# A change to a kernel

A Trainium2 kernel in raw Bass. Each change is traced through the code before it is run; then its result is given, and at the end why.

## The inputs

From the reference program:

~~~python
D_MODEL = 1024
BATCH = 1
SEQ = 256
DEPTH = 4
N_MIXERS = 3
N_A = (DEPTH + 2) // 3
N_B = (DEPTH + 1) // 3
N_C = DEPTH // 3
N_HEADS = 16
HEAD_DIM = D_MODEL // N_HEADS
D_FF = ((8 * D_MODEL // 3 + 127) // 128) * 128
ROPE_THETA = 500000.0
ROT_DIM = HEAD_DIM // 4
Q_BLOCK = 128
EPS = 1e-6
NEG = -1e30
MOBA_BLOCK = 256
MOBA_TOPK = 3
MOBA_Q_CHUNK = 32
MLA_Q_RANK = 384
MLA_KV_RANK = 256
MLA_NOPE = 64
MLA_ROPE = 32
MLA_V = 64
MLA_IN = MLA_Q_RANK + MLA_KV_RANK + MLA_ROPE
DEPTH_2 = 2
H_A = 4
DH_A = 64
W_A = H_A * 2 * DH_A
ROPE_THETA_2 = 10000.0
H_B = 8
N_B_2 = 64
W_B = H_B * N_B_2
R_W = 64
R_A = 64
R_G = 160
RWKV_LN_EPS = 64e-5
H_C = 4
DK_C = 128
DV_C = 128
W_C = H_C * DK_C
HGRN_CHUNK = 32
D_FF_2 = 2816
N_MOD = 9
P_A = 3 * W_A
P_B = 3 * W_B + R_W + R_A + R_G
P_C = 4 * W_C
P_G = 3 * D_MODEL
P_TOTAL = P_A + P_B + P_C + P_G
_drawn_inputs = setup_inputs
def setup_inputs(seed=0):
    out = dict(first_inputs(seed))
    for name, value in second_inputs(seed + 1).items():
        if name != "x":
            out[name + "_2"] = value
    return out
def setup_inputs(seed=0):
    import zlib
    import numpy as np
    out = dict(_drawn_inputs(seed))
    spreads = {}
    factors = {'norm_ffn1': 3.247,
     'norm_ffn2': 3.848,
     'mla_q_norm': 8.0,
     'mla_kv_norm': 8.0,
     'final_norm': 2.759,
     'norm_w_2': 6.021,
     'qk_norm_w_2': 22.105,
     'lambda_qk_2': 5.908,
     'subln_w_2': 200.0,
     'rwkv_w2_2': 4.087,
     'rwkv_a0_2': 8.0,
     'rwkv_k_k_2': 200.0,
     'rwkv_k_a_2': 4.399,
     'rwkv_ln_w_2': 200.0,
     'rwkv_ln_b_2': 200.0,
     'hgrn_lower_bounds_2': 8.0,
     'hgrn_norm_w_2': 37.126}
    for name, (base, spread) in spreads.items():
        noise = np.random.default_rng([zlib.crc32(name.encode()), seed]).standard_normal(out[name].shape)
        drawn = base * np.exp(spread * noise) if base else spread * noise
        out[name] = __import__('jax').numpy.asarray(drawn.astype(out[name].dtype))
    for name, factor in factors.items():
        out[name] = (out[name] * factor).astype(out[name].dtype)
    return out
~~~

## The kernel

This version passes the check below. Parts that the changes do not touch are left out, as marked.

~~~python
import math
from contextlib import ExitStack
import numpy as np
import concourse.bass as bass
from concourse import mybir
F32 = mybir.dt.float32
F32R = mybir.dt.float32r
I32 = mybir.dt.int32
ALU = mybir.AluOpType
ACT = mybir.ActivationFunctionType
AX = mybir.AxisListType
P = 128
D = 1024
KC = D // P
SEQ = 256
NT = SEQ // P
# ... lines 17 to 44 left out
BC = W_B // P
# ... lines 46 to 49 left out
VEC_2 = {}
# ... lines 51 to 54 left out
    VEC_2[_name] = _row
# ... lines 56 to 68 left out
    def half(self, per, add=0):
# ... lines 70 to 83 left out
    def at(self, layer, name, k=0):
        return self.sem, layer * len(self.order) + self.first[name] + k
    def next(self, name):
        assert self.order[self.raised % len(self.order)] == name, (name, self.raised)
        self.raised += 1
        return self.sem, 1
# ... lines 90 to 93 left out
        self.even = 0
# ... lines 95 to 103 left out
        self.lin = 0
# ... lines 105 to 133 left out
def program(nc, A, out):
    ctx = ExitStack()
    with ctx:
# ... lines 137 to 140 left out
        bank = [ctx.enter_context(nc.psum_tensor(f"bank{i}", [P, 512], F32)) for i in range(8)]
        proj_ps = bank[0:2]
        turn_ps = bank[2]
        down_ps = bank[3:7]
        aux_ps = bank[7]
# ... lines 146 to 152 left out
        oT = [o_all[:, i * BC:(i + 1) * BC, :] for i in range(2)]
# ... lines 154 to 208 left out
        vec = sb("vec", [P, 5, P])
# ... lines 210 to 252 left out
        modrow = sb("modrow", [P, 3, D])
# ... lines 254 to 275 left out
        headsum = sb("headsum", [P, P])
# ... lines 277 to 286 left out
        rw_r, rw_k, rw_v_, rw_a = (view(BC, SEQ) for _ in range(4))
        rw_kk, rw_p, rw_t0, rw_t1, rw_t2 = (view(BC, SEQ) for _ in range(5))
        rw_xwa, rw_xg1, rw_xg2 = view(SEQ), view(SEQ), view(SEQ)
# ... lines 290 to 338 left out
        ev_even, ev_odd = sem("ev_even"), sem("ev_odd")
# ... lines 340 to 350 left out
        ln_ev = sem("ln_ev")
# ... lines 352 to 367 left out
        rw_v = Events(sem("rwkv_vector"), ("kk_sq", 1), ("rk", 1), ("expo", 1), ("scaled", 1),
                      ("mats", 16), ("xt", 4), ("x", 4 * LV), ("un0", 1), ("state_c", 1), ("un1", 1),
                      ("ln_ss", 1), ("ln", 1), ("out", 1))
        rw_pe = Events(sem("rwkv_tensor"), ("lora", 1), ("kk_ss", 1), ("vtok", 1), ("bonus", 1), ("kb_turn", 1),
# ... lines 372 to 375 left out
        inv_copied = Events(sem("inverse_copied"), ("copy", 4 * (LV - 1)))
        rw_act = Events(sem("rwkv_scalar"), ("lora_in", 1), ("lora_out", 1), ("kk_norm", 1), ("vtok_c", 1),
# ... lines 378 to 418 left out
        def _(pool):
# ... lines 420 to 535 left out
            for l in range(DEPTH_2):
# ... lines 537 to 547 left out
                for s in range(4 * LV):
# ... lines 549 to 551 left out
                    else:
                        pool.wait_ge(*rw_v.at(l, "mats", 8 * (u // 2) + 7))
# ... lines 554 to 556 left out
                pool.wait_ge(*rw_v.at(l, "ln_ss"))
# ... lines 558 to 562 left out
        def _(sp):
# ... lines 564 to 638 left out
            def linear(w, blocks):
                kc = w.shape[0] // P
                for lo, width in blocks:
                    st = Step(n.load)
                    room(st)
                    dst = wproj[st.odd][:, 0:kc * width].rearrange("p (c n) -> p c n", c=kc)
                    src = w.rearrange("(c p) n -> p c n", p=P)
                    mid = kc // 2
                    for a, b in ((0, mid), (mid, kc)):
                        sp.dma_start(dst[:, a:b], src[:, a:b, lo:lo + width]).then_inc(w_in[st.odd], DMA)
                    n.load += 1
# ... lines 650 to 672 left out
            def small_loads():
# ... lines 674 to 678 left out
                for l in range(DEPTH_2):
                    whole = 14 * P
                    row(1 + l, VEC_2["mu"], A["rwkv_mu_2"][l, 0:whole])
                    sp.dma_start(vec_row[VEC_2["mu"] + 14:VEC_2["mu"] + 15, 1 + l, 0:P_B - whole],
                                  A["rwkv_mu_2"][l:l + 1, whole:P_B]).then_inc(rest_in, DMA)
                    for name in ("w0", "a0", "k_k", "k_a", "ln_w", "ln_b"):
                        row(1 + l, VEC_2[name], A[f"rwkv_{name}_2"][l])
                    row(1 + l, VEC_2["r_k"], A["rwkv_r_k_2"][l].rearrange("h n -> (h n)"))
                    row(1 + l, VEC_2["subln"], A["subln_w_2"][l])
                    row(1 + l, VEC_2["hnorm"], A["hgrn_norm_w_2"][l])
                    for k in range(DEPTH_2):
                        row(1 + l, VEC_2[f"bound{k}"], A["hgrn_lower_bounds_2"][k])
                    row(1 + l, VEC_2["norm_w"], A["norm_w_2"][l].rearrange("a b -> (a b)"))
# ... lines 692 to 700 left out
            for l in range(DEPTH):
# ... lines 702 to 704 left out
                if l % 3 == 0:
                    more_heads(A["sb_w_qkv"][l // 3])
                    linear(A["sb_w_o"][l // 3], WO_BLOCKS)
                elif l % 3 == 1:
                    more_heads(A["moba_w_qkv"][l // 3])
                    linear(A["moba_w_o"][l // 3], WO_BLOCKS)
                else:
                    linear(A["mla_w_in"][l // 3], MLA_BLOCKS)
                    heads_mla(A["mla_w_uq"][l // 3], A["mla_w_ukv"][l // 3])
                    linear(A["mla_w_o"][l // 3], WO_BLOCKS)
                ffn(*gate_up_1("ffn2_w_gate_up", l), A["ffn2_w_down"][l], True,
                    gate_up_1("ffn1_w_gate_up", l + 1) if l < DEPTH - 1 else gate_up_2(0, 0))
            for l in range(DEPTH_2):
                ffn(*gate_up_2(l, 0), A["ffn_w_down_2"][l, 0], False)
# ... lines 719 to 725 stand in the diff
                        gate_block(l, 4 * i + 2 * h, w, P_A + P_B + P_C + i * D + lo)
                        gate_block(l, 4 * i + 2 * h + 1, A[name][l], lo)
                for h, (lo, width) in enumerate(WO_BLOCKS):
                    gate_block(l, 12 + h, A["w_out_2"][l], lo)
                ffn(*gate_up_2(l, 1), A["ffn_w_down_2"][l, 1], True, gate_up_2(l + 1, 0) if l < DEPTH_2 - 1 else None)
        @block.tensor
        def _(pe):
            n = Counts()
            def turn(kc, at_col=0):
                for g in range((kc + 1) // 2):
                    if g % 2 == 0:
                        ps, done, copied, k = turn_ps, tr_even, ev_even, n.even
                        n.even += 1
                    else:
                        ps, done, copied, k = aux_ps, tr_odd, ev_odd, n.odd
# ... lines 741 to 743 left out
                    for c in range(2 * g, min(2 * g + 2, kc)):
                        for t in range(NT):
                            at = ((c - 2 * g) * NT + t) * P
                            cols = slice(at_col + c * P, at_col + (c + 1) * P)
                            last = nc.tensor.transpose(ps[:, at:at + P], tok[:, t, cols], ident[:, :])
                    last.then_inc(done, 1)
            def turned():
                pe.wait_ge(ev_even, n.even)
                if n.odd:
                    pe.wait_ge(ev_odd, n.odd)
            def turn_x(t, scaled):
# ... lines 755 to 757 left out
                elif n.hidden == 0:
# ... lines 759 to 762 left out
                for h in range(2):
                    for c in range(BC):
                        cols = slice((BC * h + c) * P, (BC * h + c + 1) * P)
                        last = nc.tensor.transpose(down_ps[2 * t + h][:, c * P:(c + 1) * P], src[:, t, cols],
# ... lines 767 to 890 left out
            def linear(src, kc, blocks, mid=None):
                turned()
                for lo, width in blocks:
                    w = Step(n.load)
                    rhs = wproj[w.odd][:, 0:kc * width].rearrange("p (c n) -> p c n", c=kc)
                    for t in range(NT):
                        if n.lin:
                            pe.wait_ge(ln_ev, 2 * n.lin - 1 + t)
                        project(w, t, src, rhs, kc, mid=mid if t == NT - 1 and (lo, width) == blocks[-1] else None)
                    n.loaded(1, 2)
                    n.lin += 1
            mod_ps = down_ps[3][:, 384:384 + MOD_COLS]
            def attend(kind, mid=None):
# ... lines 904 to 954 left out
                def turn_pair(i):
# ... lines 956 to 961 left out
                    if heads_cat:
                        for hd in range(2):
                            ps = (turn_ps, down_ps[2])[hd]
# ... lines 965 to 1145 left out
            def project_f(blocks, banks=proj_ps, free=False):
                for b, (lo, width) in enumerate(blocks):
                    w = Step(n.load)
                    slot = wproj[w.odd][:, 0:KC * width].rearrange("p (c n) -> p c n", c=KC)
                    for half in range(2):
                        if half == 0:
                            pe.wait_ge(w_in[w.odd], n.dmas(w, 2))
                        if not free:
                            pe.wait_ge(ln_ev, 2 * n.lin - 1 + half)
                        for q in range(2 * half, 2 * half + 2):
                            m = min(P, width - q * P)
                            if m <= 0:
                                continue
                            for c in range(KC):
                                last = nc.tensor.matmul(
                                    banks[half][0:m, (q % 2) * SEQ:(q % 2 + 1) * SEQ],
                                    slot[:, c, q * P:q * P + m], xT[:, c, :], start=(c == 0), stop=(c == KC - 1))
                        last.then_inc(proj_done, 1)
                    n.loaded(1, 2)
                    n.lin += 1
            def mod_sums(ps, columns=range(MOD_COLS)):
                if columns[0] == 0:
                    pe.wait_ge(mod_added, n.mod + 1)
                for j in columns:
                    last = nc.tensor.matmul(ps[:, j:j + 1], mod_acc[j // 2][:, j % 2 * P:(j % 2 + 1) * P], ones[:, 0:1],
# ... lines 1171 to 1174 left out
                elif columns[0] == 0:
                    last.then_inc(mod_begun, 1)
            def mod_row(l, k, half):
# ... lines 1178 to 1180 left out
                for c in range(BC):
                    at = (3 * k + 2) * KC + BC * half + c
                    last = nc.tensor.matmul(aux_ps[:, c * P:(c + 1) * P], modcol[:, l, at:at + 1].broadcast_to([P, P]),
                                            ident[:, :], start=True, stop=True)
                last.then_inc(rows_made, 1)
                n.rows += 1
            def token_rows(t, ps):
                w = Step(n.load)
                project(w, t, xT, wproj[w.odd][:, :].rearrange("p (c n) -> p c n", c=KC), KC, ps=ps)
                if t == NT - 1:
# ... lines 1191 to 1201 stand in the diff
                for c in range(BC):
                    dst, cols, g_ps = lora(c)
                    nc.tensor.matmul(down_ps[c // 2][:, dst], lora_w[0:64, 0, cols], rw_xwa[0:64], start=True,
                                     stop=True)
                    nc.tensor.matmul(down_ps[2 + c // 2][:, dst], lora_w[64:128, 0, cols], rw_xwa[64:128],
                                     start=True, stop=True)
                for c in range(BC):
                    dst, cols, g_ps = lora(c)
                    nc.tensor.matmul(g_ps[:, dst], lora_w[:, 1, cols], rw_xg1[:], start=(c % 2 == 0), stop=False,
                                     skip_group_check=True)
                for c in range(BC):
                    dst, cols, g_ps = lora(c)
# ... lines 1214 to 1222 stand in the diff
                def from_state(ps, c, which, start):
                    return nc.tensor.matmul(ps[:, c * P:(c + 1) * P], kr_in[:, c, which, :], state[:, c, :],
                                            start=start and c == 0, stop=not start, skip_group_check=True)
                def of_heads(ps, t, kind, by, start, stop, heads=range(8)):
                    for q in heads:
                        cols = slice(q * N_B, (q + 1) * N_B)
                        last = nc.tensor.matmul(ps[:, cols], mats(t, q)[:, kind], by[:, cols], start=start and q == 0, stop=stop,
                                                skip_group_check=True)
                    return last
                def inverse_times(t):
                    for q in range(8):
                        cols = slice(q * N_B, (q + 1) * N_B)
# ... lines 1235 to 1254 stand in the diff
                pe.wait_ge(*rw_v.at(l, "scaled"))
                for c in range(BC):
                    nc.tensor.transpose(down_ps[2][:, c * P:(c + 1) * P], k_end[:, c, :], ident[:, :])
                    last = nc.tensor.transpose(down_ps[3][:, c * P:(c + 1) * P], b_end[:, c, :], ident[:, :])
                last.then_inc(*rw_pe.next("kb_turn"))
                pe.wait_ge(*rw_act.at(l, "kb_c"))
                for k in range(16):
                    t, q = divmod(k, 8)
                    if k >= 4:
                        pe.wait_ge(*rw_v.at(l, "mats", k - 4))
                    c, base = q // 2, 64 * (q % 2)
                    ps = down_ps[q % 4][:, :].rearrange("p (a b n) -> p a b n", a=2, b=2)
                    rows = slice(base, base + 64)
                    for a, sources in enumerate(((kh, k1), (bh, b1))):
                        for blk, src in enumerate(sources):
                            lo = t * P + blk * BLK
                            last = nc.tensor.matmul(ps[:, a, :, blk * BLK:(blk + 1) * BLK],
                                                    src[rows, c, t * P:(t + 1) * P],
                                                    kr_all[rows, c, :, lo:lo + BLK], start=True, stop=True)
                    last.then_inc(*rw_pe.next("mat"))
                pe.wait_ge(*rw_v.at(l, "mats", 7))
                of_heads(turn_ps, 0, 0, v_tok[:, 0], True, True).then_inc(*rw_pe.next("w0"))
                token_rows(1, aux_ps)
                y_ps = (proj_ps[0], proj_ps[1], turn_ps, aux_ps)
                for u in range(4):
                    pe.wait_ge(*rw_v.at(l, "xt", u))
                    if u == 2:
                        pe.wait_ge(*rw_act.at(l, "wc0"))
                    if u == 3:
                        pe.wait_ge(ln_ev, 2 * n.lin)
                    for q in range(4):
                        last = nc.tensor.transpose(y_ps[u][:, q * P:(q + 1) * P], invT[u][:, q, :], ident[:, :])
                    last.then_inc(*rw_pe.next("x0"))
                def product_with_inverse(s):
                    i, u = divmod(s, 4)
                    if i:
                        pe.wait_ge(*inv_copied.at(l, "copy", s - 4))
                    else:
                        pe.wait_ge(*rw_act.at(l, "x0c", u))
# ... lines 1294 to 1298 left out
                def corrections(s):
                    i, u = divmod(s, 4)
                    pe.wait_ge(*rw_act.at(l, "yc", s))
                    if s >= 2:
                        pe.wait_ge(*rw_v.at(l, "x", s - 2))
# ... lines 1304 to 1307 left out
                def turn_inverse(s):
                    pe.wait_ge(*rw_v.at(l, "x", s))
                    if s >= 2:
                        pe.wait_ge(*inv_copied.at(l, "copy", s - 2))
# ... lines 1312 to 1323 left out
                pe.wait_ge(*rw_v.at(l, "x", 4 * (LV - 1) + 1))
                inverse_times(0)
                of_heads(turn_ps, 1, 0, v_tok[:, 1], True, False)
                pe.wait_ge(*rw_v.at(l, "un0"))
# ... lines 1328 to 1333 left out
                last.then_inc(*rw_pe.next("state"))
                of_heads(proj_ps[0], 0, 1, v_tok[:, 0], True, False)
                of_heads(proj_ps[0], 0, 3, u_neg, False, True, range(4))
                pe.wait_ge(*rw_v.at(l, "state_c"))
                for c in range(BC):
                    last = from_state(turn_ps, c, 0, False)
                last.then_inc(*rw_pe.next("w1"))
                of_heads(proj_ps[0], 0, 3, u_neg, False, True, range(4, 8)).then_inc(*rw_pe.next("o0"))
                for c in range(BC):
                    from_state(proj_ps[1], c, 1, True)
                pe.wait_ge(*rw_v.at(l, "x", 4 * (LV - 1) + 3))
                pe.wait_ge(*rw_act.at(l, "wc1"))
                inverse_times(1)
                of_heads(proj_ps[1], 1, 1, v_tok[:, 1], False, False)
                pe.wait_ge(*rw_v.at(l, "un1"))
                of_heads(proj_ps[1], 1, 3, u_neg, False, True).then_inc(*rw_pe.next("o1"))
            def split_linear(l, b, x, w_x, kc, mid=None):
# ... lines 1351 to 1368 left out
                pe.wait_ge(ln_ev, 2 * n.lin - 1)
# ... lines 1370 to 1372 left out
                pe.wait_ge(ln_ev, 2 * n.lin)
# ... lines 1374 to 1380 left out
            def hgrn(l):
                def values(i):
                    pe.wait_ge(*hg_acc.at(l, "acc", i))
                    if i == 0:
                        pe.wait_ge(ln_ev, 2 * n.lin)
# ... lines 1386 to 1399 left out
                for t in range(NT):
                    pe.wait_ge(*rw_act.at(l, f"oc{t}"))
# ... lines 1402 to 1409 left out
                pe.wait_ge(*rw_v.at(l, "ln"))
# ... lines 1411 to 1418 left out
                for i in range(n_lv):
# ... lines 1420 to 1423 left out
                    banks = down_ps[2:4] if i % 2 == 0 else down_ps[0:2]
# ... lines 1425 to 1488 left out
        def _(act):
# ... lines 1490 to 1506 left out
            def round_columns(f, w, src=None, parts=range(2)):
                src = wproj[w.odd] if src is None else src
                for half in parts:
                    act.wait_ge(f_in[f.odd][half], f.half(2 * DMA, 2 * DMA))
                    cols = slice(half * BC * 512, (half + 1) * BC * 512)
                    nc.scalar.copy(rounded(wproj_hi[w.odd][:, cols]), src[:, cols]).then_inc(cols_hi, 1)
            def round_pair(i, w, parts=range(2)):
                for half in parts:
                    act.wait_ge(pair_in[w.odd][half], i.half(3 * DMA, 3 * DMA))
                    cols = pair_half(half)
                    nc.scalar.copy(rounded(wproj_hi[w.odd][:, cols]), wproj[w.odd][:, cols]).then_inc(pair_hi, 1)
            def round_rows(f):
                act.wait_ge(d_in[f.odd], f.half(DMA, DMA))
                nc.scalar.copy(rounded(wdown_hi[f.odd][:]), wdown[f.odd][:]).then_inc(rows_rounded, 1)
# ... lines 1521 to 1534 left out
            def ffn(scaled, lead, ffn_next, final=False, besides={}, pairs_next=False):
                def step(k, st, w):
# ... lines 1537 to 1555 left out
                    nc.scalar.copy(rounded(actT_hi[st.odd][:, :]), turn_ps[:, :]).then_inc(ff_copied, 1)
# ... lines 1557 to 1581 left out
            def attend(kind):
                def evac(i, w, t):
# ... lines 1584 to 1587 left out
                    width = 448 if kind == "mla" else 384
# ... lines 1589 to 1591 left out
                    else:
                        nc.scalar.copy(pair_qkv(kind, i, n.pair)[:, t, 0:width],
                                       proj_ps[t][:, 0:width]).then_inc(at_ev, 1)
# ... lines 1595 to 1604 left out
                def softplus_tails(i, u):
# ... lines 1606 to 1613 left out
                    for hd in range(2):
                        nc.scalar.activation(soft[:, hd], soft[:, hd], ACT.Ln, bias=1.0).then_inc(sb_soft, 1)
                def weights(i, hd):
# ... lines 1617 to 1619 left out
                    for t in range(NT):
                        last = nc.scalar.activation(score[:, hd, t], score[:, hd, t], ACT.Exp,
                                                    bias=negmax[:, hd, t:t + 1],
# ... lines 1623 to 1627 left out
                def copy_pt(i, hd):
# ... lines 1629 to 1631 left out
                    nc.scalar.copy(probT[:, hd, :], down_ps[2 + hd][:, 0:384]).then_inc(at_ptc, 1)
                def copy_outputs(i, c):
                    act.wait_ge(ot_turned, i.n(1, 1))
                    nc.scalar.copy(o_all[:, bass.ds(c.n(), 1), :].rearrange("p c s -> p (c s)"),
                                   aux_ps[:, SEQ:2 * SEQ]).then_inc(ot_copied, 1)
# ... lines 1637 to 1695 left out
            def skip_linear(blocks):
                n.load += len(blocks)
                n.lin += len(blocks)
# ... lines 1699 to 1701 left out
            def mla():
                for b, (lo, width) in enumerate(MLA_BLOCKS):
                    for t in range(NT):
                        act.wait_ge(proj_done, 2 * n.load + 1 + t)
                        nc.scalar.activation(mla_c[:, t, lo:lo + width], proj_ps[t][:, 0:width], ACT.Copy,
                                             scale=rstd[:, t:t + 1]).then_inc(ln_ev, 1)
# ... lines 1708 to 1714 left out
                    n.lin += 1
                n.rstd += 1
                copy_odd(5, lambda c: mla_gains[:, c:c + 1])
                attend("mla")
                out_proj(KC)
            def keep(dst, banks, halves):
                for half in halves:
                    act.wait_ge(proj_done, 2 * n.load + 1 + half)
                    nc.scalar.copy(dst[:, half * 512:(half + 1) * 512], banks[half][:, :]).then_inc(ln_ev, 1)
                if halves[-1] == 1:
# ... lines 1725 to 1731 stand in the diff
                            m = min(P, width - (2 * half + q) * P)
                            at = 4 * b + 2 * half + q
                            last = nc.scalar.activation(dst[0:m], proj_ps[half][0:m, q * SEQ:(q + 1) * SEQ],
                                                        ACT.Copy, scale=one_less[0:m, at:at + 1])
# ... lines 1736 to 1768 stand in the diff
                nc.scalar.activation(kr_all[:, :, 1], rw_p, ACT.Exp)
                nc.scalar.activation(kh, rw_p, ACT.Exp, scale=-1.0)
                nc.scalar.activation(k1, k1, ACT.Exp)
                nc.scalar.activation(kr_in, kr_in, ACT.Exp)
                nc.scalar.activation(k_end, k_end, ACT.Exp).then_inc(*rw_act.next("exps"))
                keep(f_raw, (turn_ps, aux_ps), range(2))
                keep(g_raw, (down_ps[0], aux_ps), range(1))
                act.wait_ge(*rw_pe.at(l, "kb_turn"))
                nc.scalar.copy(kb_tok[:, 0], down_ps[2][:, :])
                nc.scalar.copy(kb_tok[:, 1], down_ps[3][:, :]).then_inc(*rw_act.next("kb_c"))
                act.wait_ge(*rw_pe.at(l, "w0"))
                nc.scalar.copy(w_tok, turn_ps[:, :]).then_inc(*rw_act.next("wc0"))
                keep(g_raw, (down_ps[0], aux_ps), range(1, 2))
                y_ps = (proj_ps[0], proj_ps[1], turn_ps, aux_ps)
                for u in range(4):
                    act.wait_ge(*rw_pe.at(l, "x0", u))
                    nc.scalar.copy(inv[u].rearrange("p q n -> p (q n)"), y_ps[u][:, :]).then_inc(*rw_act.next("x0c"))
                for s in range(4 * LV):
                    if 3 <= s < 4 * (LV - 1) + 3:
                        act.wait_ge(*inv_turned.at(l, "turn", s - 3))
                        nc.scalar.copy(inv[(s - 3) % 4].rearrange("p q n -> p (q n)"),
                                       down_ps[2 + (s - 3) % 2][:, :]).then_inc(*inv_copied.next("copy"))
                    act.wait_ge(*rw_y.at(l, "y", s))
                    nc.scalar.copy(y_sb[s % 4].rearrange("p q n -> p (q n)"),
                                   y_ps[s % 4][:, :]).then_inc(*rw_act.next("yc"))
                act.wait_ge(*rw_pe.at(l, "w1"))
                nc.scalar.copy(w_tok, turn_ps[:, :]).then_inc(*rw_act.next("wc1"))
                for t in range(NT):
                    act.wait_ge(*rw_pe.at(l, f"o{t}"))
                    nc.scalar.copy(tok[:, t, 0:W_B], proj_ps[t][:, :]).then_inc(*rw_act.next(f"oc{t}"))
            def round_block(l, b, halves=range(2)):
# ... lines 1800 to 1803 left out
                for half in halves:
                    which, count = hybrid_landed(l, b)
                    act.wait_ge(hy_in[which][half], count)
                    chunks = slice(half * kc // 2, (half + 1) * kc // 2)
                    src = raw_and_lo(b, st.odd)[0][:, 0:kc * 512].rearrange("p (c n) -> p c n", c=kc)
                    nc.scalar.copy(rounded(block_hi(b)[:, chunks, :]), src[:, chunks, :]).then_inc(hy_hi, 1)
            def hgrn(l):
# ... lines 1811 to 1815 left out
                nc.scalar.activation(h_t, h_t, ACT.Ln, bias=1.0).then_inc(*hg_ln.next("ln"))
# ... lines 1817 to 1820 left out
                if l > 0:
# ... lines 1822 to 1824 left out
                    nc.scalar.activation(h_t, h_t, ACT.Ln, bias=1.0).then_inc(*hb_ln.next("ln"))
                for i, m in enumerate(LEVELS + [P]):
# ... lines 1827 to 1832 left out
                    if i == 0:
                        act.drain()
                        for t in range(NT):
                            act.wait_ge(proj_done, 2 * n.load + 1 + t)
                            nc.scalar.copy(first_gate[:, t, :], proj_ps[t][:, :]).then_inc(ln_ev, 1)
                        copy_odd(BC, lambda c: vec[:, 1 + l, w + c:w + c + 1],
                                 lambda c: vec[:, 1 + l, b_at + c:b_at + c + 1], oT[1])
                    if i == 1:
                        for half in range(2):
                            chunks = slice(half * BC, (half + 1) * BC)
                            nc.scalar.copy(rounded(xg_hi[:, chunks, :]), xT[:, chunks, :]).then_inc(*parts_hi.next("x"))
                    if i == 2:
                        nc.scalar.copy(rounded(o_hi[0][:]), oT[0][:]).then_inc(*parts_hi.next("o0"))
                    if i == 3:
                        act.wait_ge(*rw_v.at(l, "out"))
                        nc.scalar.copy(rounded(o_hi[1][:]), oT[1][:]).then_inc(*parts_hi.next("o1"))
# ... lines 1849 to 1854 left out
                nc.scalar.activation(first_gate, first_gate, ACT.Sigmoid).then_inc(first_gate_ready, 1)
            def hybrid(l):
# ... lines 1857 to 1860 left out
                for b in range(0, 12, 2):
                    for t in range(NT if b else 0):
                        if t == 0:
                            act.wait_ge(ln_ev, 2 * (n.lin + b))
                        act.wait_ge(proj_done, 2 * (n.load + b) + 1 + t)
                        nc.scalar.activation(gate[:, t, :], proj_ps[t][:, :], ACT.Sigmoid).then_inc(ln_ev, 1)
                    if b == 2:
                        at = VEC_2["hnorm"]
                        for g, (ps, done, seen) in enumerate(((turn_ps, tr_even, n.even), (aux_ps, tr_odd, n.odd))):
                            act.wait_ge(done, seen + 1)
                            nc.scalar.activation(rounded(o_hi[2][:, 2 * g:2 * g + 2, :]),
                                                 ps[:, :].rearrange("p (c s) -> p c s", c=2), ACT.Copy,
                                                 scale=vec[:, 1 + l, at:at + 1]).then_inc(*parts_hi.next("o2"))
# ... lines 1874 to 1879 left out
                for g in range(4):
                    ps, done, seen = ((turn_ps, tr_even, n.even), (aux_ps, tr_odd, n.odd))[g % 2]
                    act.wait_ge(done, seen + 1 + g // 2)
                    nc.scalar.copy(rounded(xg_hi[:, 2 * g:2 * g + 2, :]),
                                   ps[:, :].rearrange("p (c s) -> p c s", c=2)).then_inc(*parts_hi.next("y"))
# ... lines 1885 to 1902 left out
            def conditioning():
                act.wait_ge(vec_ready, 1)
                nc.scalar.activation(cond[:, :], vec[:, 0, VEC_1["c"]:VEC_1["c"] + KC], ACT.Silu).then_inc(cond_ready, 1)
# ... lines 1906 to 1908 left out
            def constants():
# ... lines 1910 to 1914 left out
                nc.scalar.activation(lows[:, 3], lows[:, 3], ACT.Ln, bias=1.0).then_inc(low_s, 1)
# ... lines 1916 to 1956 left out
        def _(v):
# ... lines 1958 to 1976 left out
            def take_x(t, gain, hi_parts=None, rest=True):
                scale, bias = gain
# ... lines 1979 to 2023 left out
            def copy_even(kc, gain=None, bias=None, dst=xT):
                for g in range(0, (kc + 1) // 2, 2):
                    v.wait_ge(tr_even, n.even + 1)
# ... lines 2027 to 2034 left out
                    last.then_inc(ev_even, 1)
# ... lines 2036 to 2251 left out
            def add_linear(blocks, then, gated=False):
                for lo, width in blocks:
                    for t in range(NT):
                        v.wait_ge(proj_done, 2 * n.load + 1 + t)
                        piece = hid[:, t, lo:lo + width]
                        if gated:
                            V.tensor_tensor(tok[:, t, lo:lo + width], proj_ps[t][:, 0:width],
                                            modrow[:, 1, lo:lo + width], ALU.mult).then_inc(ln_ev, 1)
                            v.drain()
                            V.tensor_tensor(piece, piece, tok[:, t, lo:lo + width], ALU.add)
                        else:
                            V.tensor_tensor(piece, piece, proj_ps[t][:, 0:width], ALU.add).then_inc(ln_ev, 1)
# ... lines 2264 to 2302 left out
            def mod_take(ps, a, b):
                at = n.mod * MOD_COLS
                V.tensor_copy(modcol[:].rearrange("p a b -> p (a b)")[:, at + a:at + b],
                              ps[:, a:b]).then_inc(mod_taken, 1)
            def mod_columns(l):
                V.tensor_tensor(modcol[:, l], modcol[:, l], vec[:, 3 + l, 0:MOD_ROWS], ALU.add)
# ... lines 2309 to 2312 left out
                w = vec[:, 1 + l, VEC_2["norm_w"]:VEC_2["norm_w"] + 3 * KC].rearrange("p (a b) -> p a b", a=3)
                return V.scalar_tensor_tensor(modA[:, l], cols[:, :, KC:2 * KC], 1.0, w, ALU.add, ALU.mult)
            def take_row(k, half):
                n.rows += 1
                v.wait_ge(rows_made, n.rows)
                V.tensor_copy(modrow[:, k, half * 512:(half + 1) * 512], aux_ps[:, :]).then_inc(rows_taken, 1)
            def layer_scalars(l):
                mu, ka, sub = VEC_2["mu"], VEC_2["k_a"], VEC_2["subln"]
                V.tensor_scalar(one_less[:, 0:15], vec[:, 1 + l, mu:mu + 15], -1.0, 1.0, ALU.mult, ALU.add)
                V.tensor_scalar(one_less[:, 15:19], vec[:, 1 + l, ka:ka + BC], -1.0, 1.0, ALU.mult, ALU.add)
                V.tensor_scalar(vec[:, 1 + l, sub:sub + 1], vec[:, 1 + l, sub:sub + 1], 1.0 - lam_init(l), None,
# ... lines 2324 to 2334 left out
                        V.tensor_scalar(hf[:, c], hf[:, c], lows[:, 4, c:c + 1], None, ALU.add)
                        V.tensor_scalar(hk[:, c], hk[:, c], lows[:, 2, c:c + 1], None, ALU.mult)
                    v.drain()
                    V.tensor_scalar(h_t, hf, -1.0, None, ALU.mult)
                    v.drain()
                    V.tensor_tensor(h_t, h_t, hf, ALU.max).then_inc(*hb_abs.next("abs"))
            def rwkv(l):
# ... lines 2342 to 2348 stand in the diff
                        for q, dst in shift_places(b, half):
                            m = min(P, width - (2 * half + q) * P)
                            mu = scalars("mu", 4 * b + 2 * half + q)
                            last = V.scalar_tensor_tensor(dst[0:m, 1:SEQ], proj_ps[half][0:m, q * SEQ:(q + 1) * SEQ - 1],
                                                          mu[0:m], dst[0:m, 1:SEQ], ALU.mult, ALU.add)
# ... lines 2354 to 2374 stand in the diff
                v.drain()
                V.tensor_tensor(rw_k, rw_k, rw_t2, ALU.mult)
                V.tensor_tensor(rw_a, rw_a, rw_kk, ALU.mult)
                v.drain()
                for c in range(BC):
                    last = V.scalar_tensor_tensor(rw_t0[:, c], rw_r[:, c], scalars("r_k", c), rw_k[:, c],
                                                  ALU.mult, ALU.mult)
                last.then_inc(*rw_v.next("rk"))
                V.tensor_scalar(rw_t1, rw_t1, -math.exp(-0.5), None, ALU.mult)
                v.drain()
                for c in range(BC):
                    V.tensor_tensor_scan(rw_p[:, c], restart[:, :], rw_t1[:, c], 0.0, ALU.mult, ALU.add)
                v.drain()
                V.tensor_tensor(kr_all[:, :, 0], rw_p, rw_t1, ALU.subtract)
# ... lines 2389 to 2402 left out
                V.tensor_tensor(kr_in[:, :, 1, BLK:P], rw_p[:, :, P + BLK:SEQ], first, ALU.add)\
                    .then_inc(*rw_v.next("expo"))
                v.wait_ge(*rw_pe.at(l, "bonus"))
# ... lines 2406 to 2408 left out
                v.wait_ge(*rw_act.at(l, "exps"))
                V.tensor_tensor(kr_all[:, :, 0], kr_all[:, :, 0], rw_kk, ALU.mult)
                V.tensor_tensor(kr_all[:, :, 1], kr_all[:, :, 1], rw_r, ALU.mult)
                V.tensor_tensor(kr_in[:, :, 0], kr_in[:, :, 0], rw_kk[:, :, P:SEQ], ALU.mult)
                V.tensor_tensor(kr_in[:, :, 1], kr_in[:, :, 1], rw_r[:, :, P:SEQ], ALU.mult)
                V.tensor_tensor(bh, kh, rw_a, ALU.mult)
                V.tensor_tensor(b1, k1, rw_a, ALU.mult)
# ... lines 2416 to 2421 left out
                v.sem_inc(*rw_v.next("scaled"))
                q_n = "p q n -> p (q n)"
                for k in range(16):
                    t, q = divmod(k, 8)
                    v.wait_ge(*rw_pe.at(l, "mat", k))
                    V.tensor_tensor(mats(t, q).rearrange(q_n), down_ps[q % 4][:, :],
                                    prod_mask[:].rearrange("p a b n -> p (a b n)"), ALU.mult)\
                        .then_inc(*rw_v.next("mats"))
# ... lines 2430 to 2434 left out
                for u in range(4):
                    V.tensor_tensor(invT[u], ident[:, :].unsqueeze(1).broadcast_to([P, 4, P]), invT[u],
                                    ALU.subtract).then_inc(*rw_v.next("xt"))
                for s in range(4 * LV):
                    v.wait_ge(*rw_z.at(l, "z", s))
                    x = invT[s % 4].rearrange(q_n)
                    V.tensor_tensor(x, x, down_ps[s % 2][:, :], ALU.subtract).then_inc(*rw_v.next("x"))
                for t in range(NT):
                    if t == 1:
                        v.wait_ge(*rw_pe.at(l, "state"))
                        V.tensor_tensor(state, down_ps[0][:, :].rearrange("p (c n) -> p c n", n=P),
                                        headsum[:, :].unsqueeze(1).broadcast_to([P, BC, P]), ALU.mult)\
                            .then_inc(*rw_v.next("state_c"))
                    v.wait_ge(*rw_pe.at(l, f"u{t}"))
                    V.tensor_scalar(u_neg, aux_ps[:, :], -1.0, None, ALU.mult).then_inc(*rw_v.next(f"un{t}"))
                v.wait_ge(ln_ev, 2 * (n.lin + 3))
# ... lines 2451 to 2454 left out
                v.wait_ge(*rw_act.at(l, "oc1"))
# ... lines 2456 to 2465 left out
                V.tensor_reduce(stats[0], sq, AX.X, ALU.add).then_inc(*rw_v.next("ln_ss"))
                decays(l)
                v.wait_ge(*rw_pool.at(l, "ln_rs"))
                V.tensor_tensor(o, o, stats[1].unsqueeze(3).broadcast_to([P, NT, H_B, N_B]), ALU.mult)\
                    .then_inc(*rw_v.next("ln"))
            def finish_rwkv(l):
                def scalars(name, c):
                    at = VEC_2[name] + c
                    return vec[:, 1 + l, at:at + 1]
# ... lines 2475 to 2481 left out
                V.tensor_tensor(oT[1][:], oT[1][:], oT[2][:], ALU.mult).then_inc(*rw_v.next("out"))
# ... lines 2483 to 2492 left out
            def hgrn(l):
# ... lines 2494 to 2504 left out
                def take(i):
                    v.wait_ge(*hg_s.at(l, "s", i))
                    banks = down_ps[0:2] if i % 2 == 0 else down_ps[2:4]
# ... lines 2508 to 2537 left out
                V.tensor_tensor(rounded(o_lo[0][:]), oT[0][:], o_hi[0][:], ALU.subtract).then_inc(*parts_lo.next("o0"))
# ... lines 2539 to 2553 left out
            def finish_hgrn(l):
# ... lines 2555 to 2562 left out
                V.tensor_tensor(rounded(o_lo[1][:]), oT[1][:], o_hi[1][:], ALU.subtract).then_inc(*parts_lo.next("o1"))
            def last_outputs(l):
# ... lines 2565 to 2571 left out
                v.sem_inc(ev_even, 1)
# ... lines 2573 to 2575 left out
            def hybrid(l, then):
# ... lines 2577 to 2579 left out
                for i in range(3):
                    for h, (lo, width) in enumerate(WO_BLOCKS):
# ... lines 2582 to 2584 left out
                        for t in range(NT):
                            if t == 0 and b == 0:
                                v.wait_ge(first_gate_ready, l + 1)
                            elif t == 0:
                                v.wait_ge(ln_ev, 2 * n.lin)
                            if t == 0 and b == 2:
                                v.wait_ge(tr_even, n.even + 1)
# ... lines 2592 to 2594 left out
                            if i == 0:
                                V.tensor_tensor(sum_at, proj_ps[t][:, :], (gate if b else first_gate)[:, t, :],
                                                ALU.mult).then_inc(ln_ev, 1)
                            else:
                                V.tensor_tensor(gate[:, t, :], proj_ps[t][:, :], gate[:, t, :], ALU.mult)
                                v.drain()
                                V.tensor_tensor(sum_at, sum_at, gate[:, t, :], ALU.add).then_inc(ln_ev, 1)
# ... lines 2602 to 2613 left out
                for g in range(4):
                    if g == 2:
                        rest_of_block(l, 12)
                    ps, copied = ((turn_ps, ev_even), (aux_ps, ev_odd))[g % 2]
# ... lines 2618 to 2627 left out
            V.tensor_copy(vec[:, 0, 0:VEC_1_ROWS], turn_ps[:, 0:VEC_1_ROWS]).then_inc(vec_ready, 1)
# ... lines 2629 to 2735 left out
                enter_ffn(1, modulated(l, 2), True)
                ffn(l < DEPTH_2 - 1, (lambda: enter_ffn(0, modulated(l + 1, 0), True)) if l < DEPTH_2 - 1 else nothing,
                    2, {0: (2, 0), 1: (2, 1)})
def lam_init(layer):
    return 0.8 - 0.6 * math.exp(-0.3 * layer)
ARENA = 20224
PAIR_COLS = KC * 384
# ... lines 2743 to 2748 stand in the diff
OTHER_GATES_AT = 5120
MLA_BLOCKS = [(0, 512), (512, MLA_IN - 512)]
CONST_DMAS = 5
VEC_DMAS = 3 + 4
REST_DMAS = DEPTH_2 * 15
SMALL_DMAS = 4
MOD_PARTS = 2 * DEPTH
# ... lines 2756 to 2775 left out
def shape_constants():
    def frequencies(theta, width):
        return np.float32(theta) ** (-np.arange(0, width, 2, dtype=np.float32) / np.float32(width))
# ... lines 2779 to 2796 left out
~~~

## The check

Each version is built for the chip and then run in the instruction-level simulator with its race detector on. The run must end, and the outputs must be finite and agree with the reference within bounds. A version can fail by a data race, a semaphore race, a deadlock, NaN or inf, wrong values, a read of memory that it has not written, or a refusal by the build. The simulator fills memory that was never written with NaN and refuses most reads of bytes that still belong to an earlier tile.

## Change 1, to the kernel above

~~~diff
--- before.py
+++ after.py
@@ -719,7 +719,7 @@
                 w = A["w_in_2"][l]
                 heads(w[:, 0:P_A], H_A)
                 linear(w, HGRN_BLOCKS[:1])
-                linear(w, RWKV_BLOCKS)
+                linear(w, [RWKV_BLOCKS[b] for b in RWKV_ORDER])
                 linear(w, HGRN_BLOCKS[2:3] + HGRN_BLOCKS[1:2] + HGRN_BLOCKS[3:])
                 for i, name in enumerate(("w_out_a_2", "w_out_b_2", "w_out_c_2")):
                     for h, (lo, width) in enumerate(WO_BLOCKS):
@@ -1191,11 +1191,14 @@
                     n.loaded(1, 2)
                     n.lin += 1
             def rwkv(l):
-                project_f(RWKV_BLOCKS[:1])
+                def block_of(i):
+                    return [RWKV_BLOCKS[RWKV_ORDER[i]]]
+                project_f(block_of(0))
                 pe.wait_ge(at_o, n.pair)
                 turn(BC)
-                project_f(RWKV_BLOCKS[1:])
+                project_f(block_of(1))
                 pe.wait_ge(*rw_act.at(l, "lora_in"))
+                pe.wait_ge(ev_even, n.even)
                 pe.wait_ge(small_in, n.small)
                 def lora(c):
                     return slice((c % 2) * SEQ, (c % 2 + 1) * SEQ), slice(c * P, (c + 1) * P), (turn_ps, aux_ps)[c // 2]
@@ -1214,9 +1217,9 @@
                     last = nc.tensor.matmul(g_ps[:, dst], lora_w[0:32, 2, cols], rw_xg2[0:32], start=False,
                                             stop=(c % 2 == 1), skip_group_check=True)
                 last.then_inc(*rw_pe.next("lora"))
-                def head_sums():
+                def head_sums(banks):
                     for half in range(2):
-                        last = nc.tensor.matmul(proj_ps[half][:, :], headsum[:, :],
+                        last = nc.tensor.matmul(banks[half][:, :], headsum[:, :],
                                                 rw_t0[:, 2 * half:2 * half + 2].rearrange("p c s -> p (c s)"),
                                                 start=True, stop=True)
                     return last
@@ -1235,20 +1238,24 @@
                         last = nc.tensor.matmul(aux_ps[:, cols], invT[2 * t + q // 4][:, q % 4], w_tok[:, cols],
                                                 start=True, stop=True)
                     last.then_inc(*rw_pe.next(f"u{t}"))
+                project_f(block_of(2))
                 pe.wait_ge(*rw_v.at(l, "kk_sq"))
-                head_sums().then_inc(*rw_pe.next("kk_ss"))
                 pe.wait_ge(*rw_act.at(l, "lora_out"))
+                head_sums((turn_ps, aux_ps)).then_inc(*rw_pe.next("kk_ss"))
+                project_f(block_of(3))
+                of_v = 2 * n.lin
+                pe.wait_ge(ln_ev, of_v - 1)
+                token_rows(0, proj_ps[0])
+                pe.wait_ge(ln_ev, of_v)
                 for t in range(NT):
                     for c in range(BC):
                         last = nc.tensor.transpose(down_ps[t][:, c * P:(c + 1) * P], rw_v_[:, c, t * P:(t + 1) * P],
                                                    ident[:, :])
                 last.then_inc(*rw_pe.next("vtok"))
-                pe.wait_ge(*rw_act.at(l, "kk_norm"))
-                for t in range(NT):
-                    token_rows(t, proj_ps[t])
+                token_rows(1, proj_ps[1])
                 pe.wait_ge(*rw_v.at(l, "rk"))
                 pe.wait_ge(ln_ev, 2 * n.lin)
-                head_sums().then_inc(*rw_pe.next("bonus"))
+                head_sums(proj_ps).then_inc(*rw_pe.next("bonus"))
                 project_f(HGRN_BLOCKS[1:2], (turn_ps, aux_ps), free=True)
                 pe.wait_ge(*rw_act.at(l, "vtok_c"))
                 token_rows(0, down_ps[0])
@@ -1725,7 +1732,31 @@
                     n.load += 1
                     n.lin += 1
             def rwkv(l):
-                for b, (lo, width) in enumerate(RWKV_BLOCKS):
+                def lora_in():
+                    act.wait_ge(ln_ev, 2 * n.lin)
+                    nc.scalar.activation(rw_xwa[0:64], rw_xwa[0:64], ACT.Tanh)
+                    nc.scalar.activation(rw_xg1[:], rw_xg1[:], ACT.Sigmoid)
+                    nc.scalar.activation(rw_xg2[0:32], rw_xg2[0:32], ACT.Sigmoid).then_inc(*rw_act.next("lora_in"))
+                def lora_out():
+                    act.wait_ge(*rw_pe.at(l, "lora"))
+                    w0, a0 = VEC_2["w0"], VEC_2["a0"]
+                    for c in range(BC):
+                        src = slice((c % 2) * SEQ, (c % 2 + 1) * SEQ)
+                        nc.scalar.activation(rw_t1[:, c], down_ps[c // 2][:, src], ACT.Sigmoid,
+                                             bias=vec[:, 1 + l, w0 + c:w0 + c + 1])
+                        nc.scalar.activation(rw_a[:, c], down_ps[2 + c // 2][:, src], ACT.Sigmoid,
+                                             bias=vec[:, 1 + l, a0 + c:a0 + c + 1])
+                    for half, ps in enumerate((turn_ps, aux_ps)):
+                        last = nc.scalar.copy(oT[2][:, 2 * half:2 * half + 2].rearrange("p c s -> p (c s)"), ps[:, :])
+                    last.then_inc(*rw_act.next("lora_out"))
+                def kk_norm():
+                    act.wait_ge(*rw_pe.at(l, "kk_ss"))
+                    for half, ps in enumerate((turn_ps, aux_ps)):
+                        last = nc.scalar.activation(rw_t2[:, 2 * half:2 * half + 2].rearrange("p c s -> p (c s)"),
+                                                    ps[:, :], ACT.Sqrt)
+                    last.then_inc(*rw_act.next("kk_norm"))
+                for i, b in enumerate(RWKV_ORDER):
+                    width = RWKV_BLOCKS[b][1]
                     for half in range(2):
                         act.wait_ge(proj_done, 2 * n.load + 1 + half)
                         for q, dst in shift_places(b, half):
@@ -1736,33 +1767,19 @@
                         last.then_inc(shift_part, 1)
                     n.load += 1
                     n.lin += 1
-                    if b == 0:
+                    if i == 0:
                         copy_odd(BC, lambda c: vec[:, 1 + l, VEC_2["subln"]:VEC_2["subln"] + 1], None, oT[0])
-                act.wait_ge(ln_ev, 2 * n.lin)
-                nc.scalar.activation(rw_xwa[0:64], rw_xwa[0:64], ACT.Tanh)
-                nc.scalar.activation(rw_xg1[:], rw_xg1[:], ACT.Sigmoid)
-                nc.scalar.activation(rw_xg2[0:32], rw_xg2[0:32], ACT.Sigmoid).then_inc(*rw_act.next("lora_in"))
-                act.wait_ge(*rw_pe.at(l, "lora"))
-                w0, a0 = VEC_2["w0"], VEC_2["a0"]
-                for c in range(BC):
-                    src = slice((c % 2) * SEQ, (c % 2 + 1) * SEQ)
-                    nc.scalar.activation(rw_t1[:, c], down_ps[c // 2][:, src], ACT.Sigmoid,
-                                         bias=vec[:, 1 + l, w0 + c:w0 + c + 1])
-                    nc.scalar.activation(rw_a[:, c], down_ps[2 + c // 2][:, src], ACT.Sigmoid,
-                                         bias=vec[:, 1 + l, a0 + c:a0 + c + 1])
-                for half, ps in enumerate((turn_ps, aux_ps)):
-                    last = nc.scalar.copy(oT[2][:, 2 * half:2 * half + 2].rearrange("p c s -> p (c s)"), ps[:, :])
-                last.then_inc(*rw_act.next("lora_out"))
-                act.wait_ge(*rw_pe.at(l, "kk_ss"))
-                for half in range(2):
-                    last = nc.scalar.activation(rw_t2[:, 2 * half:2 * half + 2].rearrange("p c s -> p (c s)"),
-                                                proj_ps[half][:, :], ACT.Sqrt)
-                last.then_inc(*rw_act.next("kk_norm"))
+                        lora_in()
+                    elif i == 1:
+                        lora_out()
+                    elif i == 2:
+                        kk_norm()
+                keep(modrow[:, 2, :], proj_ps, range(1))
                 act.wait_ge(*rw_pe.at(l, "vtok"))
                 for t in range(NT):
                     last = nc.scalar.copy(v_tok[:, t, :], down_ps[t][:, :])
                 last.then_inc(*rw_act.next("vtok_c"))
-                keep(modrow[:, 2, :], proj_ps, range(2))
+                keep(modrow[:, 2, :], proj_ps, range(1, 2))
                 nc.scalar.preload_act_table_set("natural_log_exp_and_others")
                 act.wait_ge(*rw_v.at(l, "expo"))
                 nc.scalar.activation(kr_all[:, :, 0], kr_all[:, :, 0], ACT.Exp)
@@ -2342,7 +2359,21 @@
                 def scalars(name, c):
                     at = VEC_2[name] + c
                     return vec[:, 1 + l, at:at + 1]
-                for b, (lo, width) in enumerate(RWKV_BLOCKS):
+                def squared_keys():
+                    v.drain()
+                    for c in range(BC):
+                        V.tensor_scalar(rw_kk[:, c], rw_k[:, c], scalars("k_k", c), None, ALU.mult)
+                    v.drain()
+                    V.tensor_tensor(rw_t0, rw_kk, rw_kk, ALU.mult).then_inc(*rw_v.next("kk_sq"))
+                def unit_keys():
+                    v.wait_ge(*rw_act.at(l, "kk_norm"))
+                    V.tensor_scalar(rw_t2, rw_t2, 1e-12, None, ALU.max)
+                    v.drain()
+                    V.reciprocal(rw_t2, rw_t2)
+                    v.drain()
+                    V.tensor_tensor(rw_kk, rw_kk, rw_t2, ALU.mult)
+                for i, b in enumerate(RWKV_ORDER):
+                    width = RWKV_BLOCKS[b][1]
                     for half in range(2):
                         n.shift += 1
                         v.wait_ge(shift_part, n.shift)
@@ -2354,21 +2385,14 @@
                         last.then_inc(ln_ev, 1)
                     n.load += 1
                     n.lin += 1
-                    if b == 0:
+                    if i == 0:
                         copy_even(BC, lambda c: vec[:, 1 + l, VEC_2["subln"]:VEC_2["subln"] + 1], None, oT[0])
+                    elif i == 1:
+                        squared_keys()
+                    elif i == 2:
+                        unit_keys()
                 v.drain()
                 flat = "p c s -> p (c s)"
-                for c in range(BC):
-                    V.tensor_scalar(rw_kk[:, c], rw_k[:, c], scalars("k_k", c), None, ALU.mult)
-                v.drain()
-                V.tensor_tensor(rw_t0, rw_kk, rw_kk, ALU.mult).then_inc(*rw_v.next("kk_sq"))
-                v.wait_ge(*rw_act.at(l, "kk_norm"))
-                V.tensor_scalar(rw_t2, rw_t2, 1e-12, None, ALU.max)
-                v.drain()
-                V.reciprocal(rw_t2, rw_t2)
-                v.drain()
-                V.tensor_tensor(rw_kk, rw_kk, rw_t2, ALU.mult)
-                v.drain()
                 for c in range(BC):
                     V.tensor_scalar(rw_t2[:, c], rw_a[:, c], scalars("k_a", c), one_less[:, 15 + c:16 + c],
                                     ALU.mult, ALU.add)
@@ -2743,6 +2767,7 @@
 CONSTANTS_END = 11712
 WO_BLOCKS = [(0, 512), (512, 512)]
 RWKV_BLOCKS = [(P_A, 512), (P_A + 512, 512), (P_A + 1024, 512), (P_A + 1536, P_B - 1536)]
+RWKV_ORDER = (3, 1, 0, 2)
 HGRN_BLOCKS = [(P_A + P_B + i * 512, 512) for i in range(4)]
 HYB = 14
 GATES_AT = 11776
~~~

### Trace

1. The hunks in order.
 - SP: the four RWKV weight loads follow `RWKV_ORDER` (3, 1, 0, 2), through `wproj` and `w_in`.
 - PE, start of `rwkv`: `project_f` runs for block 3, then `turn(BC)`, then block 1. A wait on `ev_even` joins the `lora_in` wait.
 - PE `head_sums(banks)`: the banks become a parameter.
 - PE, middle: block 0, `kk_ss` into `turn_ps`/`aux_ps`, block 2, `token_rows(0)`, the `vtok` transposes into `down_ps[0:2]`, `token_rows(1)`, then bonus into `proj_ps`. New waits on `ln_ev` at `of_v - 1` and `of_v`.
 - ACT: `lora_in`, `lora_out` and `kk_norm` move into the block loop; `keep(modrow[:, 2, :])` splits around `vtok_c`.
 - DVE: `squared_keys` and `unit_keys` move into the loop.
 - Constant `RWKV_ORDER`.

2. Do loads and consumers agree? SP loads `[RWKV_BLOCKS[b] for b in RWKV_ORDER]`. PE takes `block_of(0..3)`; ACT and DVE loop over `enumerate(RWKV_ORDER)`. Widths are 288, 512, 512, 512 (P_B = 1824). Each index occurs once, and `at = 4 * b + 2 * half + q` keeps the true block number for `one_less` and `mu`. The weight DMA count stays four blocks of two. The orders match.

3. Does block 3 exist before the lora work? ACT after i = 0 runs `act.wait_ge(ln_ev, 2 * n.lin)` with `n.lin` already raised. Both DVE increments of block 3 are therefore in, and `rw_xwa`, `rw_xg1`, `rw_xg2` are complete. PE waits `lora_in` before reading them. The read of the inputs is ordered.

4. Are `turn_ps` and `aux_ps` free for the lora matmuls? `turn(BC)` with BC = 4 uses g = 0 on `turn_ps` and g = 1 on `aux_ps`. DVE copies the first and raises `ev_even`; PE now has `pe.wait_ge(ev_even, n.even)`. ACT runs `copy_odd` before `lora_in()`, so `lora_in` follows the odd copy on ACT's FIFO queue. Both banks are free.

5. Can this first part deadlock? ACT's `lora_in` needs DVE's two `ln_ev` increments of i = 0, which need only ACT's two `shift_part` increments. PE issues block 1 before waiting `lora_in`, so ACT reaches `lora_out` after block 1. PE lora needs `lora_in` and the even copy. DVE then finishes block 1 and `squared_keys` without needing `lora_out`. No cycle appears.

6. `kk_ss`: PE waits `kk_sq` and `lora_out` before writing `turn_ps`/`aux_ps`. DVE's `kk_sq` is raised after a drain and the square into `rw_t0`; ACT's `lora_out` comes after its copies of both banks. `kk_norm` reads the same two banks after `kk_ss`. The later overwrite of `rw_t0` for `rk` comes after DVE waited `kk_norm`, hence after PE read it. The DVE read of `rw_a` and `rw_t1` is also behind `kk_norm`, which ACT raises after `lora_out`. These close.

7. Event orders: PE raises lora, kk_ss, vtok, bonus; ACT raises lora_in, lora_out, kk_norm, vtok_c; DVE raises kk_sq, then rk. These match the printed `Events` tuples, so the assertion in `next` holds.

8. Does `unit_keys` block DVE? It needs `kk_norm`, which needs `kk_ss`. PE issues that after block 0 and before block 2. Block 2's `project_f` waits for `ln_ev` values from block 0's DVE work, done before `unit_keys`. No cycle.

9. Who raises `ln_ev` near `of_v`? Let L = `of_v`, that is 2 * `n.lin` after block 2 (v). Its halves are raised by DVE, in `last.then_inc(ln_ev, 1)`: half 0 makes L - 1, half 1 makes L. PE code:
 `pe.wait_ge(ln_ev, of_v - 1)`, `token_rows(0, proj_ps[0])`, `pe.wait_ge(ln_ev, of_v)`.
 The rows therefore start after DVE's half 0 only. `token_rows` goes through `project`, whose body is left out, but the ACT side waits for its `proj_done`.

10. Can anything else raise `ln_ev` before DVE's half 1? On ACT, after the i = 3 loop, comes `keep(modrow[:, 2, :], proj_ps, range(1))`. It does `act.wait_ge(proj_done, 2 * n.load + 1 + half)`, a copy of `proj_ps[0]`, then `.then_inc(ln_ev, 1)`. Its wait is met by `token_rows(0)`. ACT raised `shift_part` for v half 1 earlier, but waits for nothing DVE does with it.
 Removed with the old code: `act.wait_ge(ln_ev, 2 * n.lin)` after all four blocks, which put every DVE increment before ACT's first `keep`. The new copy of that wait sits at i = 0 only.

11. Trip by hand. `ln_ev` = L - 1 and DVE has v half 1 pending. PE runs the token rows, and `proj_done` rises. ACT copies and increments, so `ln_ev` = L. PE's `wait_ge(ln_ev, of_v)` passes without DVE's half 1. It then transposes `rw_v_[:, c]` for c = 2, 3 and lets `token_rows(1, proj_ps[1])` overwrite a bank that DVE may still read. The wait can be met by either of two increments from two engines that nothing orders. The architecture page of the Trainium skill says the engines run in parallel and synchronise only through semaphores, so queue order on ACT gives nothing about DVE.

12. Could another path order them? `unit_keys` precedes block 2 on DVE, so `kk_norm` says nothing about half 1. `vtok` is waited for only after this `keep`. Contrast `hybrid`, where ACT does `act.wait_ge(ln_ev, 2 * (n.lin + b))` before its own increments. No such wait stands here.

13. Remaining places. The bonus wait at 2 * `n.lin` equals L + 2 and needs all four increments, so it is unambiguous. It also puts `kk_norm`'s read of `turn_ps`/`aux_ps` before the HGRN projection into them. `keep(..., range(1, 2))` advances `n.load` once, which matches. `down_ps[0:2]` were released by `lora_out` before `vtok`.

14. Weighing: the `ln_ev` ambiguity exists in the dependency structure in both layers. In time, eight wide matmuls probably outlast DVE's short half, so values may well come out right and no hang is expected. Early release, if taken, would be a data race behind the same wait. The forecast is that the race detector reports the semaphore `ln_ev` first.

Verdict before the run: it fails with a semaphore race (chance of passing: 10 in 100).

### Result

The version failed with a semaphore race.

~~~text
SemaphoreRace: Activation (I-20451) increments semaphore 157:ln_ev from 30 to 31 and is not ordered after PE (I-12242)'s wait for it >= 30, which can be met by DVE (I-24261) (incremented it to 30) and also by this update: on hardware the wait may pass after either.
~~~

## Trying a fix

Steps 10 and 11 found this. The message is layer 0: 10 earlier blocks, one HGRN block and four RWKV blocks give `of_v` = 30. DVE supplied 30, and ACT's first `keep` made 31. A repair must order that increment after DVE's 30; waiting on ACT keeps PE's early token rows.

~~~diff
--- before.py
+++ after.py
@@ -1775,4 +1775,5 @@
                     elif i == 2:
                         kk_norm()
+                act.wait_ge(ln_ev, 2 * n.lin)
                 keep(modrow[:, 2, :], proj_ps, range(1))
                 act.wait_ge(*rw_pe.at(l, "vtok"))
~~~

After the loop ACT's `2 * n.lin` equals PE's `of_v`, so ACT adds nothing until both DVE halves are counted. DVE needs only `shift_part` and `kk_norm`, both raised earlier on ACT, so no cycle arises. The second `keep` follows `token_rows(1)`, which already stands behind `of_v`. No count changes. The remaining risk is a hidden fault among the earlier writes to shared buffers, whose other users are partly left out. Chance of passing: 87 in 100.

The patched version passed the check.

The run confirms that the added wait clears the reported race and that no second fault showed behind it; the patched version was not run on a chip. It cures the fault: ACT's increment now follows both DVE halves. It gives up only the overlap of ACT's copy out of `proj_ps[0]` with DVE's last half. PE's early `token_rows(0, proj_ps[0])` stays. The try's "must" is too strict. PE could wait for `of_v + 1` in place of `of_v` before the transposes, so that the wait counts ACT's first increment too. PE could also wait for `of_v` before `token_rows(0, proj_ps[0])`, which puts ACT's increment after the wait but gives up the early rows. Neither was run. The try's list of what DVE needs also leaves out `tr_even`, for which `copy_even` waits; PE raises it in `turn(BC)`, before block 1, so there is still no cycle.

## Why change 1 failed

Where an increment that a wait did not count could stand in for one that it counted, it is safe only if it is ordered after that wait or after the increments that the wait counted. ACT's first `keep` had neither order against PE's new wait for `of_v`; the message says that "the wait may pass after either". Before the change, ACT's wait for `2 * n.lin` after all four blocks gave the second order. A run on the chip could go wrong (not run): `token_rows(1, proj_ps[1])` could write the bank DVE reads, a `PSUM_COLLISION` on the Trainium skill's PSUM page.

The trace in hindsight. The forecast was right. Steps 9 to 11 decided it and hold. Step 11 runs the order in which ACT makes the value L; the simulator ran the other, with DVE first, and reported the same ambiguity. Step 9 rests on the left-out body of `project`, and step 11 on the left-out `shift_places` for which chunks half 1 fills. Step 14's "probably outlast" is a guess about timing that no run shows. The message settles that an unlucky order is not needed for the failure. The patched version, which adds one wait, shows that the semaphore and deadlock doubts closed in steps 2 to 8 and 13 did not fail the check.

To carry over. When a wait is moved or removed, check each semaphore that two engines raise. Against every wait that does not count it and that it could meet in place of a counted increment, an increment must still come after that wait, or after the increments that the wait counted; otherwise the wait can be met by either.
